# A change to a kernel

A Trainium2 kernel in raw Bass. Each change is traced through the code before it is run; then its result is given, and at the end why.

## The inputs

From the reference program:

~~~python
D_MODEL = 1024
BATCH = 1
SEQ = 512
DEPTH = 2
GRID_W = 64
CTX_LEN = 256
EPS = 1e-6
A_HEADS = 4
A_QK_DIM = 64
A_V_DIM = 2 * A_QK_DIM
B_HEADS = 8
B_HEAD_DIM = 64
A_Q_W = A_HEADS * 2 * A_QK_DIM
A_V_W = A_HEADS * A_V_DIM
B_W = B_HEADS * B_HEAD_DIM
ATTN_SPLITS = [A_Q_W, 2 * A_Q_W, 2 * A_Q_W + A_V_W, 2 * A_Q_W + A_V_W + B_W, 2 * A_Q_W + A_V_W + 2 * B_W]
ATTN_IN_W = 2 * A_Q_W + A_V_W + 3 * B_W
ATTN_OUT_W = A_V_W + B_W
Q_BLOCK = 128
NA_ROWS = 8
NA_COLS = 16
ROPE_BASE = 10000.0
CHUNK = 128
C_GROUPS = 8
C_WIDTH = D_MODEL
C_GROUP_W = C_WIDTH // C_GROUPS
PEER_HEADS = 8
N_KEYS = 128
N_EXPERTS = N_KEYS * N_KEYS
PEER_KEY_DIM = 256
PEER_HALF = PEER_KEY_DIM // 2
PEER_TOPK = 16
PEER_BLOCK = 128
N_ATTN_LAYERS = (DEPTH + 1) // 2
N_CHUNK_LAYERS = DEPTH // 2
kernel_name = "hybrid_diffattn_natten_chunkgmlp_peer_prefix"
_drawn_inputs = setup_inputs
def setup_inputs(seed: int = 0) -> dict:
    key = jax.random.key(seed)
    ks = jax.random.split(key, 26)
    D = D_MODEL
    La, Lc = N_ATTN_LAYERS, N_CHUNK_LAYERS
    def nrm(k, shape, s):
        return jax.random.normal(k, shape, jnp.float32) * s
    return {
        "x": nrm(ks[0], (BATCH, SEQ, D), 1.0),
        "c": nrm(ks[1], (BATCH, D), 1.0),
        "ctx": nrm(ks[2], (BATCH, CTX_LEN, D), 1.0),
        "c_ctx": nrm(ks[3], (D,), 1.0),
        "w_mod": nrm(ks[4], (DEPTH, D, 6 * D), D ** -0.5),
        "b_mod": nrm(ks[5], (DEPTH, 6 * D), 0.02),
        "attn_w_in": nrm(ks[6], (La, D, ATTN_IN_W), D ** -0.5),
        "attn_w_out": nrm(ks[7], (La, ATTN_OUT_W, D), ATTN_OUT_W ** -0.5),
        "lambda_q1": nrm(ks[8], (La, A_QK_DIM), 0.1),
        "lambda_k1": nrm(ks[9], (La, A_QK_DIM), 0.1),
        "lambda_q2": nrm(ks[10], (La, A_QK_DIM), 0.1),
        "lambda_k2": nrm(ks[11], (La, A_QK_DIM), 0.1),
        "subln_g": 1.0 + nrm(ks[12], (La, A_V_DIM), 0.05),
        "na_rpb": nrm(ks[13], (La, B_HEADS, 2 * NA_ROWS - 1, 2 * NA_COLS - 1), 0.5),
        "chunk_w_in": nrm(ks[14], (Lc, D, 2 * C_WIDTH), D ** -0.5),
        "chunk_b_in": nrm(ks[15], (Lc, 2 * C_WIDTH), 0.02),
        "chunk_ln_g": 1.0 + nrm(ks[16], (Lc, C_WIDTH), 0.05),
        "chunk_ln_b": nrm(ks[17], (Lc, C_WIDTH), 0.02),
        "chunk_w_s": nrm(ks[18], (Lc, C_GROUPS, CHUNK, CHUNK), CHUNK ** -0.5),
        "chunk_b_s": 1.0 + nrm(ks[19], (Lc, C_GROUPS, CHUNK), 0.05),
        "chunk_w_out": nrm(ks[20], (Lc, C_WIDTH, D), C_WIDTH ** -0.5),
        "peer_w_query": nrm(ks[21], (DEPTH, D, PEER_HEADS * PEER_KEY_DIM), D ** -0.5),
        "peer_sub_keys": nrm(ks[22], (DEPTH, PEER_HEADS, 2, N_KEYS, PEER_HALF), PEER_HALF ** -0.5),
        "peer_u": nrm(ks[23], (DEPTH, N_EXPERTS, D), D ** -0.5),
        "peer_v": nrm(ks[24], (DEPTH, N_EXPERTS, D), PEER_HEADS ** -0.5),
        "final_norm_g": 1.0 + nrm(ks[25], (D,), 0.05),
    }
def setup_inputs(seed=0):
    import zlib
    import numpy as np
    out = dict(_drawn_inputs(seed))
    spreads = {}
    factors = {'lambda_k1': 5.891, 'lambda_q2': 6.397, 'chunk_b_in': 3.39, 'chunk_ln_b': 4.607}
    for name, (base, spread) in spreads.items():
        noise = np.random.default_rng([zlib.crc32(name.encode()), seed]).standard_normal(out[name].shape)
        drawn = base * np.exp(spread * noise) if base else spread * noise
        out[name] = jnp.asarray(drawn.astype(out[name].dtype))
    for name, factor in factors.items():
        out[name] = (out[name] * factor).astype(out[name].dtype)
    return out
~~~

## The kernel

This version passes the check below. Parts that the changes do not touch are left out, as marked.

~~~python
import math
from contextlib import ExitStack
import numpy as np
import concourse.bass as bass
from concourse import mybir
F32 = mybir.dt.float32
F32R = mybir.dt.float32r
BF16 = mybir.dt.bfloat16
U32 = mybir.dt.uint32
ACT = mybir.ActivationFunctionType
ALU = mybir.AluOpType
AX = mybir.AxisListType.X
P = 128
D = 1024
KT = D // P
T = 512
TT = T // P
TC = 256
TK = T + TC
KK = TK // P
CW = 512
NMOD = 6 * D // CW
GRID_W = 64
NA_ROWS, NA_COLS = 8, 16
HA, HB, DH = 4, 8, 64
QK_SCALE = DH ** -0.5
LAM_INIT = 0.8 - 0.6 * math.exp(-0.3 * 0)
EPS = 1e-6
PH, NKEY, TOPK = 8, 128, 16
HP = 2 * PH
NE = NKEY * NKEY
DEPTH = 2
NEG = -3.0e38
MASKED = -1.0e30
RING = 3
# ... lines 36 to 48 left out
FULL, SHORT = 4, 4
NCAND = FULL * TOPK + (TOPK - FULL) * SHORT
BASE = 17408
def at_least(eng, sem, value):
    if isinstance(value, int) and value <= 0:
        return
    eng.wait_ge(sem, value)
class Chain:
    def __init__(self, eng, sem, start=0):
        self.eng, self.sem, self.n = eng, sem, start
# ... lines 59 to 62 left out
def backbone(nc, a, out):
    with ExitStack() as ctx:
        def sb(name, kib, shape, dt=F32):
            return nc.alloc_sbuf_tensor_at(name, shape, dt, offset=BASE + int(kib * 1024))
        def sem(name):
            return ctx.enter_context(nc.semaphore(name))
        hT = sb("hT", 0, [P, KT, T])
        mods = sb("mods", 16, [P, DEPTH, 6 * KT, 2])
        ones = sb("ones", 16.75, [P, P])
        ident = sb("ident", 17.25, [P, P])
# ... lines 73 to 83 left out
        lamv = sb("lamv", 22.25, [P, 8])
# ... lines 85 to 91 left out
        ring = [sb(f"ring{n}", 134 + 16 * n, [P, KT, CW]) for n in range(RING + 1)]
# ... lines 93 to 97 left out
        xc = sb("xc", 40, [P, KT, TC])
        ctxT = sb("ctxT", 48, [P, KT, TC])
        qaT = sb("qaT", 56, [P, HA, T])
        kaT = sb("kaT", 64, [P, HA, TK])
        qbT = sb("qbT", 76, [P, HB // 2, T])
        kbT = sb("kbT", 84, [P, HB // 2, TK])
        va = sb("va", 96, [P, KK, CW])
        vb = sb("vb", 108, [P, KK, CW])
        cosT = sb("cosT", 120, [P, T])
        sinT = sb("sinT", 122, [P, T])
        ropein = sb("ropein", 124, [P, 2, T])
        rot = sb("rot", 132, [P, P])
# ... lines 110 to 122 stand in the diff
        rz = sb("rz", 200.75, [P, 64])
        nlr = sb("nlr", 201, [P, 16])
        lng = sb("lng", 40, [P, D])
        lnb = sb("lnb", 44, [P, D])
        bsb = sb("bsb", 48, [P, KT, P])
        wsT = sb("wsT", 52, [P, KT, P])
        bvrow = sb("bvrow", 56, [1, D])
# ... lines 130 to 133 left out
        vsb = sb("vsb", 72, [P, TT, D])
# ... lines 135 to 143 left out
        ring_lo = [sb(f"ring_lo{n}", 134 + 16 * n, [P, KT, CW], F32R) for n in range(RING + 1)]
        ohi = sb("ohi", 56, [P, KT, T], F32R)
# ... lines 146 to 177 left out
        Vraw = [sb(f"Vraw{n}", at, [P, D]) for n, at in enumerate((108, 112, 84))]
        Vhi = [sb(f"Vhi{n}", at, [P, D], F32R) for n, at in enumerate((116, 120, 88))]
        Vlo = [sb(f"Vlo{n}", at, [P, D], F32R) for n, at in enumerate((124, 128, 92))]
        act = [sb(f"act{n}", at, [P, T]) for n, at in enumerate((132, 80, 82, 72))]
        Gin = [sb(f"Gin{n}", at, [P, NCHT, NGRP, CHT]) for n, at in enumerate((198, 96))]
        Hf = [sb(f"Hf{n}", 24 + 2 * n, [P, T]) for n in range(2)]
        Hhi = [sb(f"Hhi{n}", 28 + 2 * n, [P, T], F32R) for n in range(3)]
        Hlo = [sb(f"Hlo{n}", 34 + 2 * n, [P, T], F32R) for n in range(3)]
# ... lines 186 to 193 stand in the diff
                  + [("gate_out", 0, c) for c in range(NOUT)] + [("query", 1, c) for c in range(NQ)])
        W_IN = 0
        W_OUT = NIN
# ... lines 197 to 200 left out
        NFIRST = 2 * D // CW
        NCH = DEPTH * NMOD
        slot_of, landed_by, before = [], [], []
        taken = [[] for _ in range(RING + 1)]
        for n, (kind, layer, c) in enumerate(chunks):
# ... lines 206 to 210 left out
        slots = [ring[k] for k in slot_of]
# ... lines 212 to 221 left out
        for c, (name, dst) in enumerate((("rope", qaT), ("rope", kaT), ("v", va), ("copy", qbT), ("copy", kbT),
                                         ("v", vb))):
# ... lines 224 to 238 left out
        modall_in = [sem(f"modall_in{c}") for c in range(2 * D // CW)]
# ... lines 240 to 254 left out
        oms_ready = sem("oms_ready")
        orms_ready = sem("orms_ready")
# ... lines 257 to 266 left out
        bias_in = [sem(f"bias_in{n}") for n in range(2)]
        score_mm = sem("score_mm")
        nmax_ready = sem("nmax_ready")
        exp_done = sem("exp_done")
        probs_ready = sem("probs_ready")
        probsT_mm = sem("probsT_mm")
        probsT_ready = sem("probsT_ready")
        av_mm = sem("av_mm")
        o_out = sem("o_out")
        osq_ready = sem("osq_ready")
        osum_mm = sem("osum_mm")
        o_normed = sem("o_normed")
# ... lines 279 to 284 left out
        S_ready = sem("S_ready")
        gate_logits = sem("gate_logits")
        gate_exp = sem("gate_exp")
# ... lines 288 to 294 stand in the diff
        G_mm = sem("G_mm")
        G_out = sem("G_out")
        G_stored = [sem(f"G_stored{n}") for n in range(2)]
# ... lines 298 to 300 left out
        mix_hi = sem("mix_hi")
        mix_split = sem("mix_split")
        mix_used = sem("mix_used")
        o_hi = sem("o_hi")
# ... lines 305 to 333 left out
        mlanded = [16 * (1 + sum(mslot[w] == mslot[m] for w in range(NH1, m))) for m in range(2 * NCH)]
        MOD_AT = [1 + i * (len(in_jobs) - 5) // (NCH - NFIRST) for i in range(NCH - NFIRST)]
        units = []
# ... lines 337 to 351 stand in the diff
        SQ = [sq0, sq0, sq, sq, sq, sq]
        RINV = [rinv, rinvc, rinv, rinv, rinv, rinv]
        NORM_BANK = [6, 6, 0, 2, 0, 2]
# ... lines 355 to 360 stand in the diff
            return slot_of[MIX[i // KT][0]]
        def mix_read(i):
            g, k = i // KT, i % KT
            return (mix_used, g * (KT - 1) + k + 1) if k < KT - 1 else MIX[g][1:]
        NW = HP + NT
        def query_tile(layer, n):
            return slot_of[W_Q[layer] + n // 4], slice(n % 4 * P, n % 4 * P + P)
        def pair_of(m):
            return m // 2 % 3, slice(m % 2 * P, m % 2 * P + P)
        def up_bank(m):
            return ps[:, m % 2, :]
        def hot_bank(half):
            return ps[:, 2 + half % 4, :]
# ... lines 374 to 393 left out
        def _(sp):
            sp.dma_start(cond[:, :, :], a["cond"]).then_inc(consts_in, 16)
            sp.dma_start(bmod[:, :, :], a["b_mod"]).then_inc(consts_in, 16)
            sp.dma_start(ones[:, :], a["ones"]).then_inc(consts_in, 16)
# ... lines 398 to 406 left out
            for c in range(NFIRST):
# ... lines 408 to 410 left out
                if c == 0:
                    for dst, name in ((cosT, "cosT"), (sinT, "sinT"), (rot, "rot"), (lamin, "lam"),
                                      (sublg, "subln_g")):
                        sp.dma_start(dst[tuple(slice(None) for _ in dst.shape)], a[name]).then_inc(tab_in, 16)
                if c >= 2:
                    load_chunk(W_IN + c - 2)
            for dst, name in ((ident, "ident"), (iota, "iota"), (iota16, "iota16"), (iota8, "iota8"),
                              (fing, "final_g"), (bu, "bu"), (mask, "mask"), (ones_row, "ones_row")):
                sp.dma_start(dst[tuple(slice(None) for _ in dst.shape)], a[name]).then_inc(tab_in, 16)
# ... lines 420 to 431 left out
                       for m in range(NH1, 2 * NCH)]
            for _, what, n in sorted(events):
# ... lines 434 to 447 stand in the diff
            load_chunk(W_Q0 + 1)
            def load_V(layer, m):
# ... lines 450 to 473 left out
            def peer_loads(layer):
                def load_U(pair):
                    if pair >= 3:
                        sp.wait_ge(up_mm, layer * NT + 2 * (pair - 2))
                    sp.dma_start(Uraw[pair % 3][:, :, :], a["UT"][layer, pair]).then_inc(U_in[pair % 3], 16)
# ... lines 479 to 528 left out
        def _(act_e):
# ... lines 530 to 535 left out
            def stats(n, while_summed=None):
                src, width, dst, layer, sh, sc, who = NORMS[n]
                for k in range(KT):
# ... lines 539 to 543 left out
                    nc.scalar.activation(SQ[n][:, k % 2, 0:width], src[:, k, :], ACT.Square).then_inc(sq_ready, 1)
# ... lines 545 to 547 left out
                nc.scalar.activation(RINV[n][:, 0:width], RINV[n][:, 0:width], ACT.Sqrt).then_inc(rms_ready, 1)
            def shift(n):
                src, width, dst, layer, sh, sc, who = NORMS[n]
                for k in range(KT):
                    act_e.wait_ge(x_scaled, n * KT + k + 1)
                    to = SPLIT_AS[n][0] if n in SPLIT_AS else dst
                    nc.scalar.activation(to[:, k, :], dst[:, k, :], ACT.Identity,
                                         bias=mods[:, layer, sh + k, who:who + 1]).then_inc(x_ready, 1)
            def split_mix(i0, i1):
                for i in range(i0, i1):
                    n = MIX[i // KT][0]
                    if i % KT == 0:
# ... lines 560 to 566 stand in the diff
            stats(1)
            act_e.wait_ge(mod_ready, 1)
            shift(0)
            shift(1)
            for j, (kind, bank, dst, rope, _, _) in enumerate(in_jobs):
                act_e.wait_ge(proj_mm, j + 1)
                if kind == "copy":
                    nc.scalar.copy(dst, bank).then_inc(proj_out, 1)
                else:
                    at_least(act_e, rope_out, rope - 1)
# ... lines 577 to 613 stand in the diff
                slot, cols = query_tile(layer, n)
                if n % 4 == 0:
# ... lines 616 to 618 left out
                nc.scalar.copy(Uhi[n % 3][:, :, :], ring[slot][:, :, cols]).then_inc(U_hi, 1)
# ... lines 620 to 622 left out
            def peer_route(layer):
# ... lines 624 to 628 left out
                def split_U(m):
                    slot, cols = pair_of(m)
                    act_e.wait_ge(U_in[slot], 16 * sum(w % 3 == slot for w in range(m // 2 + 1))
# ... lines 632 to 636 left out
                    nc.scalar.copy(Uhi[(HP + m) % 3][:, :, :], Uraw[slot][:, :, cols]).then_inc(U_hi, 1)
                split_query(layer, 2)
                for n in range(HP):
# ... lines 640 to 642 left out
                    nc.scalar.copy(qT[n % 2][:, :], ps[:, 2 + n % 2, :]).then_inc(q_out, 1)
# ... lines 644 to 668 left out
                for m in range(NT):
# ... lines 670 to 674 left out
                    if m in EXP_AT:
                        r = EXP_AT[m]
                        act_e.wait_ge(gate_logits, layer * TT + r + 1)
                        nc.scalar.activation(pick[r][:, 3, :, :], pick[r][:, 3, :, :], ACT.Exp).then_inc(gate_exp, 1)
# ... lines 679 to 685 left out
            def split_V(layer, m):
                act_e.wait_ge(V_in[m % 3], 16 * sum(w % 3 == m % 3 for w in range(m + 1))
# ... lines 688 to 690 left out
                nc.scalar.copy(Vhi[m % 3][:, :], Vraw[m % 3][:, :]).then_inc(V_hi, 1)
# ... lines 692 to 699 left out
            def u_out(c):
                for f in range(4 * c, 4 * c + 4):
                    act_e.wait_ge(u_mm, f + 1)
                    nc.scalar.activation(uT[:, f, :], ps[:, f, :], ACT.Gelu_apprx_tanh,
                                         bias=bu[:, f:f + 1]).then_inc(u_gelu, 1)
# ... lines 705 to 714 left out
            nc.scalar.activation(rstd[:, 0, :], rstd[:, 0, :], ACT.Sqrt).then_inc(std_ready, 1)
# ... lines 716 to 720 left out
            for k in range(KT):
                act_e.wait_ge(y_ready, k + 1)
                nc.scalar.copy(yhi[:, k, :], yT[:, k, :]).then_inc(y_hi, 1)
# ... lines 724 to 729 left out
        def _(pe):
            def chunk_landed(n):
                pe.wait_ge(w_in[slot_of[n]], landed_by[n])
            def modulation(i):
# ... lines 734 to 740 left out
                mm.then_inc(mod_mm, 1)
            def modulation_by_rows(i):
# ... lines 743 to 747 left out
                mm.then_inc(mod_mm, 1)
# ... lines 749 to 769 left out
            for j, (kind, bank, _, rope, c, operands) in enumerate(in_jobs):
# ... lines 771 to 780 left out
                for k in range(KT):
# ... lines 782 to 784 left out
                    mm = nc.tensor.matmul(bank, w, x, start=(k == 0), stop=(k == KT - 1))
                mm.then_inc(proj_mm, 1)
                if j >= 1 and in_jobs[j - 1][0] == "rope":
                    rotate(in_jobs[j - 1][3])
                for i, at in enumerate(MOD_AT):
                    if at == j - 2:
                        modulation(NFIRST + i)
            pe.wait_ge(proj_out, sum(job[0] == "copy" for job in in_jobs))
# ... lines 793 to 844 stand in the diff
                    pe.wait_ge(ready, count + k + 1)
                    for j in range(4):
                        bank = ps[:, g % 2 * 4 + j, :]
                        for i, (w, x) in enumerate(tile(g, k, j)):
                            mm = nc.tensor.matmul(bank, w, x, start=(k == 0 and i == 0),
                                                  stop=(k == KT - 1 and i == 2 and bias is None))
                        if k == KT - 1:
                            if bias is not None:
                                mm = bias(g, bank)
                            mm.then_inc(sem, 1)
                    if k < KT - 1:
                        mm.then_inc(mix_used, 1)
# ... lines 857 to 864 stand in the diff
                    rows = slice(j * P, j * P + P)
                    whi, wlo = mixhi_of(g * KT + k)[:, :], ring_lo[mix_slot(g * KT)][:, k, :]
                    return (hi[:, k, rows], whi), (lo[:, k, rows], whi), (hi[:, k, rows], wlo)
# ... lines 868 to 871 left out
            def peer_route(layer):
                def key_scores(n):
                    i = layer * HP + n
                    pe.wait_ge(q_out, i + 1)
                    at_least(pe, S_ready, i - 1)
                    for r in range(TT):
                        mm = nc.tensor.matmul(ps[:, 4 + n % 2, r * P:(r + 1) * P], qT[n % 2][:, r * P:(r + 1) * P],
                                              keysT[:, n, :], start=True, stop=True)
                    mm.then_inc(score_done, 1)
                pe.wait_ge(keys_in, 16 * (layer + 1))
                for n in range(HP):
# ... lines 883 to 885 left out
                    slot, cols = query_tile(layer, n)
                    for k in range(KT):
                        if n == 0:
                            pe.wait_ge(x_split, 2 * layer * KT + k + 1)
                        hi, lo = Uhi[n % 3][:, k, :], ring_lo[slot][:, k, cols]
                        for j, (w, x) in enumerate(((hi, xhi), (hi, xlo), (lo, xhi))):
                            mm = nc.tensor.matmul(ps[:, 2 + n % 2, :], w, x[:, k, :],
                                                  start=(k == 0 and j == 0), stop=(k == KT - 1 and j == 2))
                    mm.then_inc(q_mm, 1)
# ... lines 895 to 897 left out
                def turn_picks(r):
# ... lines 899 to 904 left out
                    mm.then_inc(pickT_mm, 1)
                def up(m):
# ... lines 907 to 918 left out
                    mm.then_inc(up_mm, 1)
                def gate_weights(b):
                    n = layer * TT * NB + b
                    pe.wait_ge(hot_ready, n + 1)
                    for i in range(2):
# ... lines 924 to 930 left out
                        mm.then_inc(G_mm, 1)
# ... lines 932 to 937 left out
            def peer_dense(layer):
                pe.wait_ge(G_out, (layer + 1) * T // 4)
                pe.wait_ge(pickT_out, (layer + 1) * TT)
                for m in range(NT):
# ... lines 942 to 944 left out
                    for d in range(KT):
# ... lines 946 to 951 left out
                        if m == NT - 1:
                            mm.then_inc(dn_last, 1)
                    if m < NT - 1:
                        mm.then_inc(dn_mm, 1)
# ... lines 956 to 969 left out
            for g in range(KT):
                at_least(pe, y_ready, g - 1)
                for tt in range(TT):
                    mm = nc.tensor.matmul(ps[:, 4 + g % 2, tt * P:(tt + 1) * P], vsb[:, tt, g * P:(g + 1) * P],
                                          wsT[:, g, :], start=True, stop=True)
                mm.then_inc(sv_mm, 1)
# ... lines 976 to 984 left out
        def _(pool):
            def mix_rest(i0, i1):
# ... lines 987 to 993 stand in the diff
                    pool.wait_ge(U_hi, layer * NW + n + 1)
                    slot, cols = query_tile(layer, n)
                    nc.gpsimd.tensor_tensor(ring_lo[slot][:, :, cols], ring[slot][:, :, cols],
                                            Uhi[n % 3][:, :, :].bitcast(F32), ALU.subtract).then_inc(U_split, 1)
                for m in range(REST_AT):
                    pool.wait_ge(U_hi, layer * NW + HP + m + 1)
                    slot, cols = pair_of(m)
                    nc.gpsimd.tensor_tensor(Ulo[slot][:, :, cols], Uraw[slot][:, :, cols],
# ... lines 1002 to 1013 left out
        def _(dve):
# ... lines 1015 to 1030 left out
            def stats(n):
# ... lines 1032 to 1036 left out
                nc.vector.reciprocal(inv[:, 0:width], inv[:, 0:width]).then_inc(rinv_ready, 1)
# ... lines 1038 to 1055 left out
            def sum_chunk(i):
# ... lines 1057 to 1071 left out
                dve.sem_inc(macc_ready, 1)
# ... lines 1073 to 1076 left out
            dve.sem_inc(mod_ready, 1)
# ... lines 1078 to 1082 left out
            nc.vector.tensor_scalar(subg8[:, :], sublg[:, :], 1.0 - LAM_INIT, None, ALU.mult).then_inc(lam_sum, 1)
            for j, (kind, _, dst, rope, _, _) in enumerate(in_jobs):
# ... lines 1085 to 1088 left out
                if kind != "rope":
                    continue
                dve.wait_ge(rope_raw, rope + 1)
                at_least(dve, rope_out, rope)
                step(nc.vector.tensor_tensor(ropetmp[:, 0, :], ropein[:, rope % 2, :], cosT[:, :], ALU.mult))
                dve.wait_ge(rope_mm, rope + 1)
                step(nc.vector.tensor_tensor(ropetmp[:, 1, :], ps[:, 4 + rope % 2, :], sinT[:, :], ALU.mult))
                nc.vector.tensor_tensor(dst, ropetmp[:, 0, :], ropetmp[:, 1, :], ALU.add).then_inc(rope_out, 1)
            modulation(0, g1, 6 * KT, 1)
            modulation(1, 0, 6 * KT, 1)
            dve.wait_ge(rope_out, 2 * HA)
# ... lines 1100 to 1185 stand in the diff
                    nc.vector.scalar_tensor_tensor(out=hT[:, f, :], in0=ps[:, f, :],
                                                   scalar=mods[:, layer, g1 + f, 0:1], in1=hT[:, f, :],
                                                   op0=ALU.mult, op1=ALU.add).then_inc(h_added, 1)
# ... lines 1189 to 1191 left out
            def peer_route(layer):
                def picks(r):
                    chosen = pick[r]
                    carry_wait()
                    def top16(rows, vals, ids, src):
                        for i in rows:
                            last = nc.vector.max(vals(i)[:, 0:8], src(i))
                        step(last)
                        carry_wait()
                        for i in rows:
                            last = nc.vector.max_index(ids(i)[:, 0:8], vals(i)[:, 0:8], src(i))
                        step(last)
                        carry_wait()
                        for i in rows:
                            last = nc.vector.match_replace(src(i), vals(i)[:, 0:8], src(i), NEG)
                        step(last)
                        carry_wait()
                        for i in rows:
                            last = nc.vector.max(vals(i)[:, 8:16], src(i))
                        step(last)
                        carry_wait()
                        for i in rows:
                            last = nc.vector.max_index(ids(i)[:, 8:16], vals(i)[:, 8:16], src(i))
# ... lines 1215 to 1275 left out
                def one_hots(r):
# ... lines 1277 to 1288 left out
                    for half in range(2):
# ... lines 1290 to 1305 left out
                        for q in range(NB // 2):
# ... lines 1307 to 1322 left out
                            last.then_inc(hot_ready, 1)
# ... lines 1324 to 1418 left out
    mask = np.where((key >= first) & (key < first + NA_COLS), 0.0, MASKED).astype(f)
# ... lines 1420 to 1468 left out
~~~

## The check

Each version is built for the chip and then run in the instruction-level simulator with its race detector on. The run must end, and the outputs must be finite and agree with the reference within bounds. A version can fail by a data race, a semaphore race, a deadlock, NaN or inf, wrong values, a read of memory that it has not written, or a refusal by the build. The simulator fills memory that was never written with NaN and refuses most reads of bytes that still belong to an earlier tile.

## Change 1, to the kernel above

~~~diff
--- before.py
+++ after.py
@@ -110,13 +110,13 @@
         mask = sb("mask", 132.5, [P, GRID_W])
         ropetmp = sb("ropetmp", 198, [P, 2, T])
         oT = sb("oT", 24, [P, KT, T])
-        btab = sb("btab", 40, [P, 2, 16, GRID_W])
-        osq = sb("osq", 48, [P, T])
-        orinv = sb("orinv", 50, [P, T])
+        btab = [sb(f"btab{n}", at, [P, 2, 16, GRID_W]) for n, at in enumerate((40, 174))]
+        osq = sb("osq", 54, [P, 2, P])
+        oms = sb("oms", 166, [P, HA, T])
         Ebuf = sb("Ebuf", 182, [P, 4, TK])
-        ATbuf = sb("ATbuf", 120, [P, 2, TK])
-        Abuf = sb("Abuf", 126, [P, 2, TK])
-        Sbuf = sb("Sbuf", 194, [P, 2, TK])
+        ATbuf = [sb(f"ATbuf{n}", at, [P, 2 * TK]) for n, at in enumerate((120, 48))]
+        Abuf = [sb(f"Abuf{n}", at, [P, 2 * TK]) for n, at in enumerate((126, 194))]
+        mxc = sb("mxc", 201.25, [P, 2, 2])
         mx = sb("mx", 200, [P, 64])
         nmx = sb("nmx", 200.25, [P, 64])
         zs = sb("zs", 200.5, [P, 64])
@@ -186,8 +186,12 @@
         G_dram = nc.dram_tensor("G_scratch", (DEPTH, NCHT, P, NKEY, CHT), F32, kind="Internal").ap()
         act_dram = nc.dram_tensor("act_scratch", (DEPTH, NT, P, T), F32, kind="Internal").ap()
         ps = ctx.enter_context(nc.psum_tensor("ps", [P, 8, T], F32))
-        def wide(pair):
-            return ps[:, 2 * pair:2 * pair + 2, :].rearrange("p b n -> p (b n)")
+        def scores_of(u):
+            b = 3 * (u % 2)
+            return ps[:, b:b + 3, :].rearrange("p b n -> p (b n)").rearrange("p (m k) -> p m k", m=2)
+        turned = ps[:, 6, :]
+        o_bank = ps[:, 7, 0:P]
+        osum_bank = ps[:, 7, P:2 * P]
         NIN, NOUT, NQ, NGI = 6, 2, 4, 4
         chunks = ([("attn_in", 0, c) for c in range(NIN)] + [("attn_out", 0, c) for c in range(NOUT)]
                   + [("query", 0, c) for c in range(NQ)] + [("gate_in", 0, c) for c in range(NGI)]
@@ -288,7 +292,7 @@
         pick_ready = sem("pick_ready")
         pickT_out = sem("pickT_out")
         bias_used = sem("bias_used")
-        near_read = sem("near_read")
+        bank_shared = sem("bank_shared")
         H_step = sem("H_step")
         pickT_mm = sem("pickT_mm")
         hot_ready = sem("hot_ready")
@@ -337,15 +341,20 @@
         for h in range(HA):
             for qt in range(TT):
                 units.append(("diff", h, qt))
-        for h in range(HB):
+        for h in range(HB // 2):
             for qt in range(TT):
                 units.append(("near", h, qt))
-        job_of = []
-        njobs = 0
-        for kind, h, qt in units:
-            job_of.append(njobs)
-            njobs += 2 if kind == "diff" else 1
+        NU = len(units)
         HEAD_END = HA * TT
+        K_ORDER = [HA, 0, 1, HA + 1, 2, 3, HA + 2, HA + 3]
+        SPLIT_AT = {22: 2, 24: 1, 26: 2, 28: 1, 30: 1}
+        NORM_AT = {21: 0, 23: 1, 25: 2, 27: 3}
+        def maps(u):
+            return 1 if units[u][0] == "diff" else 2
+        def pieces(u):
+            return ((0, 4), (4, KK)) if maps(u) == 1 else ((0, 4), (4, 8), (8, 2 * KK))
+        def turned_before(u):
+            return sum(len(pieces(w)) for w in range(max(u, 0)))
         sh1, sc1, g1, sh2, sc2, g2 = [KT * n for n in range(6)]
         NORMS = [(hT, T, xm, 0, sh1, sc1, 0), (ctxT, TC, xc, 0, sh1, sc1, 1), (hT, T, xm, 0, sh2, sc2, 0),
                  (hT, T, xm, 1, sh1, sc1, 0), (hT, T, xm, 1, sh2, sc2, 0), (hT, T, xm, None, None, None, 0)]
@@ -355,6 +364,8 @@
         SPLIT_AS = {2: (xhi, xlo), 3: (ghi, glo), 4: (xhi, xlo)}
         MIX = [(W_OUT, h_mm, 4), (W_OUT + 1, h_mm, KT), (W_GIN, v_mm, TT), (W_GIN + 1, v_mm, 2 * TT),
                (W_GIN + 2, u_mm, 4), (W_GIN + 3, u_mm, KT), (W_GOUT, h_mm, KT + 4), (W_GOUT + 1, h_mm, 2 * KT)]
+        def mix_row(i):
+            return K_ORDER[i % KT] if i < 2 * KT else i % KT
         def mixhi_of(i):
             return mixhi[0 if i < 2 * KT else 1][i % 4]
         def mix_slot(i):
@@ -434,14 +445,15 @@
                 (load_chunk if what == "chunk" else load_mod_half)(n)
             for n in range(W_OUT, W_OUT + NOUT):
                 load_chunk(n)
-            for h in range(HB):
+            for h in range(HB // 2):
                 if h < 2:
                     sp.wait_ge(proj_mm, len(in_jobs))
                 else:
                     sp.wait_ge(bias_used, h - 1)
-                sp.dma_start(btab[:, h % 2, :, :], a["btab"][h]).then_inc(bias_in[h % 2], 16)
+                sp.dma_start(btab[h % 2][:, :, :, :], a["btab"][2 * h:2 * h + 2].rearrange("h p s k -> p h s k")
+                             ).then_inc(bias_in[h % 2], 16)
+            sp.wait_ge(mix_used, 1)
             load_chunk(W_Q0 + 2)
-            sp.wait_ge(mix_used, 1)
             load_chunk(W_Q0 + 3)
             sp.dma_start(keysT[:, :, :], a["keysT"][0]).then_inc(keys_in, 16)
             load_chunk(W_Q0)
@@ -560,7 +572,7 @@
                         act_e.wait_ge(w_in[slot_of[n]], landed_by[n])
                     if i >= 4:
                         act_e.wait_ge(*mix_read(i - 4))
-                    nc.scalar.copy(mixhi_of(i)[:, :], slots[n][:, i % KT, :]).then_inc(mix_hi, 1)
+                    nc.scalar.copy(mixhi_of(i)[:, :], slots[n][:, mix_row(i), :]).then_inc(mix_hi, 1)
             act_e.wait_ge(h_in, 16)
             stats(0)
             act_e.wait_ge(ctx_in, 16)
@@ -577,37 +589,57 @@
                     nc.scalar.copy(ropein[:, rope % 2, :], bank).then_inc(rope_raw, 1)
             act_e.wait_ge(lam_sum, 1)
             nc.scalar.activation(lamv[:, 2:4], lamv[:, 0:2], ACT.Exp).then_inc(lam_exp, 1)
-            def evac_probsT(u):
-                act_e.wait_ge(probsT_mm, u + 1)
-                at_least(act_e, av_mm, u - 1)
-                nc.scalar.copy(ATbuf[:, u % 2, :], wide(2)[:, 0:TK]).then_inc(probsT_ready, 1)
-            def finish(u):
-                evac_probsT(u)
+            def exps(u, m):
+                j = 2 * u + m
+                if m == 0:
+                    act_e.wait_ge(nmax_ready, u + 1)
+                    at_least(act_e, probs_ready, u - 1)
+                nc.scalar.activation(Ebuf[:, j % 4, :], scores_of(u)[:, m, :], ACT.Exp, bias=nmx[:, j:j + 1],
+                                     scale=QK_SCALE, accum_out=zs[:, j:j + 1]).then_inc(exp_done, 1)
+            def probsT_out(u, n):
+                b0, b1 = pieces(u)[n]
+                act_e.wait_ge(probsT_mm, turned_before(u) + n + 1)
+                if n == 0:
+                    at_least(act_e, av_mm, u - 1)
+                nc.scalar.copy(ATbuf[u % 2][:, b0 * P:b1 * P], turned[:, 0:(b1 - b0) * P]).then_inc(probsT_ready, 1)
+            def outputs(u):
                 kind, h, qt = units[u]
-                if kind == "diff" and qt == TT - 1:
-                    act_e.wait_ge(oms_ready, h + 1)
-                    nc.scalar.activation(osq[:, :], osq[:, :], ACT.Sqrt).then_inc(orms_ready, 1)
-            for u, (kind, h, qt) in enumerate(units):
-                j = job_of[u]
-                for m in range(2 if kind == "diff" else 1):
-                    act_e.wait_ge(nmax_ready, j + m + 1)
-                    first_over = [w for w in range(u) if job_of[w] <= j + m - 4]
-                    if first_over:
-                        act_e.wait_ge(probs_ready, first_over[-1] + 1)
-                    src = wide((j + m) % 2)[:, 0:TK] if kind == "diff" else Sbuf[:, (j + m) % 2, :]
-                    nc.scalar.activation(Ebuf[:, (j + m) % 4, :], src, ACT.Exp, bias=nmx[:, j + m:j + m + 1],
-                                         scale=QK_SCALE if kind == "diff" else 1.0,
-                                         accum_out=zs[:, j + m:j + m + 1]).then_inc(exp_done, 1)
-                if u >= 2:
-                    finish(u - 2)
-            act_e.wait_ge(av_mm, HEAD_END)
-            split_mix(0, 4)
-            finish(len(units) - 2)
-            finish(len(units) - 1)
-            act_e.wait_ge(o_normed, HA)
-            act_e.wait_ge(o_out, len(units))
-            for k in range(KT):
-                nc.scalar.copy(ohi[:, k, :], oT[:, k, :]).then_inc(o_hi, 1)
+                act_e.wait_ge(av_mm, u + 1)
+                f = h if kind == "diff" else HA + h
+                nc.scalar.copy(oT[:, f, qt * P:(qt + 1) * P], o_bank).then_inc(o_out, 1)
+                if kind == "diff":
+                    at_least(act_e, osum_mm, u - 1)
+                    nc.scalar.activation(osq[:, u % 2, :], o_bank, ACT.Square).then_inc(osq_ready, 1)
+            done_rows = 0
+            def split_rows(n):
+                for k in K_ORDER[n:n + 1]:
+                    if k < HA:
+                        act_e.wait_ge(o_normed, k + 1)
+                    else:
+                        act_e.wait_ge(o_out, HEAD_END + (k - HA + 1) * TT)
+                    nc.scalar.copy(ohi[:, k, :], oT[:, k, :]).then_inc(o_hi, 1)
+            exps(0, 0)
+            exps(0, 1)
+            for u in range(NU + 1):
+                for n in range(2):
+                    if u + 1 < NU:
+                        exps(u + 1, n)
+                    if u < NU:
+                        probsT_out(u, n)
+                if u >= 1:
+                    outputs(u - 1)
+                if u < NU and maps(u) == 2:
+                    probsT_out(u, 2)
+                if u == HEAD_END + 3:
+                    act_e.wait_ge(oms_ready, HEAD_END)
+                    nc.scalar.activation(oms[:, :, :], oms[:, :, :], ACT.Sqrt).then_inc(orms_ready, 1)
+                for _ in range(SPLIT_AT.get(u, 0)):
+                    split_rows(done_rows)
+                    done_rows += 1
+                if u == NU - 3:
+                    act_e.wait_ge(av_mm, HEAD_END)
+                    split_mix(0, 4)
+            split_rows(KT - 1)
             split_mix(4, 2 * KT)
             def split_query(layer, n):
                 w = W_Q[layer] + n // 4
@@ -793,52 +825,59 @@
             pe.wait_ge(rope_out, 2 * HA)
             def scores(u):
                 kind, h, qt = units[u]
-                for m in range(2 if kind == "diff" else 1):
-                    j = job_of[u] + m
-                    if j - 2 < 2 * HEAD_END:
-                        at_least(pe, exp_done, j - 1)
-                    else:
-                        pe.wait_ge(near_read, j - 1 - 2 * HEAD_END)
-                    if kind == "diff":
-                        q, kx, f, lo = qaT, kaT, h, DH * m
-                    else:
-                        q, kx, f, lo = qbT, kbT, h // 2, DH * (h % 2)
-                    for c0, c1 in ((0, T), (T, TK)):
-                        mm = nc.tensor.matmul(wide(j % 2)[:, c0:c1], q[lo:lo + DH, f, qt * P:(qt + 1) * P],
-                                              kx[lo:lo + DH, f, c0:c1], start=True, stop=True)
-                    mm.then_inc(score_mm, 1)
+                at_least(pe, exp_done, 2 * (u - 1))
+                q, kx = (qaT, kaT) if kind == "diff" else (qbT, kbT)
+                for m, c0, c1 in ((0, 0, T), (1, 0, TC), (1, TC, TK), (0, T, TK)):
+                    lo = DH * m
+                    if (m, c1) == (0, TK):
+                        pe.wait_ge(bank_shared, u + 1)
+                    mm = nc.tensor.matmul(scores_of(u)[:, m, c0:c1], q[lo:lo + DH, h, qt * P:(qt + 1) * P],
+                                          kx[lo:lo + DH, h, c0:c1], start=True, stop=True)
+                    if (m, c0) == (1, 0):
+                        mm.then_inc(bank_shared, 1)
+                mm.then_inc(score_mm, 1)
+            def turn(u, n):
+                b0, b1 = pieces(u)[n]
+                pe.wait_ge(probs_ready, u + 1)
+                at_least(pe, probsT_ready, turned_before(u) + n)
+                for b in range(b0, b1):
+                    mm = nc.tensor.transpose(turned[:, (b - b0) * P:(b - b0 + 1) * P],
+                                             Abuf[u % 2][:, b * P:(b + 1) * P], ident[:, :])
+                mm.then_inc(probsT_mm, 1)
             def av(u):
                 kind, h, qt = units[u]
-                pe.wait_ge(probsT_ready, u + 1)
+                pe.wait_ge(probsT_ready, turned_before(u + 1))
                 at_least(pe, o_out, u)
+                at_least(pe, oms_ready, min(u, HEAD_END))
                 for kt in range(KK):
-                    if kind == "diff":
-                        dst, v = ps[:, 6, qt * P:(qt + 1) * P], va[:, kt, h * P:(h + 1) * P]
-                    else:
-                        lo = DH * (h % 2)
-                        dst, v = ps[lo:lo + DH, 6, qt * P:(qt + 1) * P], vb[:, kt, h * DH:(h + 1) * DH]
-                    mm = nc.tensor.matmul(dst, v, ATbuf[:, u % 2, kt * P:(kt + 1) * P],
-                                          start=(kt == 0), stop=(kt == KK - 1))
+                    for m in range(maps(u)):
+                        if kind == "diff":
+                            to, v = o_bank, va[:, kt, h * P:(h + 1) * P]
+                        else:
+                            to, v = o_bank[m * DH:(m + 1) * DH, :], vb[:, kt, (2 * h + m) * DH:(2 * h + m + 1) * DH]
+                        b = m * KK + kt
+                        mm = nc.tensor.matmul(to, v, ATbuf[u % 2][:, b * P:(b + 1) * P],
+                                              start=(kt == 0), stop=(kt == KK - 1))
                 mm.then_inc(av_mm, 1)
-                if kind == "diff" and qt == TT - 1:
-                    pe.wait_ge(osq_ready, h + 1)
-                    nc.tensor.matmul(ps[:, 6, :], ones[:, :], osq[:, :], start=True, stop=True).then_inc(osum_mm, 1)
-                    pe.wait_ge(oms_ready, h + 1)
+            def square_sum(u):
+                pe.wait_ge(osq_ready, u + 1)
+                nc.tensor.matmul(osum_bank, ones[:, :], osq[:, u % 2, :], start=True, stop=True).then_inc(osum_mm, 1)
             scores(0)
-            for u in range(len(units) + 2):
-                if u + 1 < len(units):
+            for u in range(NU + 1):
+                if 2 <= u and u - 2 < HEAD_END:
+                    square_sum(u - 2)
+                if u < NU:
+                    turn(u, 0)
+                if u + 1 < NU:
                     scores(u + 1)
-                if 1 <= u <= len(units):
-                    pe.wait_ge(probs_ready, u)
-                    at_least(pe, probsT_ready, u - 1)
-                    for kt in range(KK):
-                        mm = nc.tensor.transpose(wide(2)[:, kt * P:(kt + 1) * P],
-                                                 Abuf[:, (u - 1) % 2, kt * P:(kt + 1) * P], ident[:, :])
-                    mm.then_inc(probsT_mm, 1)
-                if u >= 2:
-                    av(u - 2)
-            pe.wait_ge(o_out, len(units))
-            pe.wait_ge(o_normed, HA)
+                if u < NU:
+                    turn(u, 1)
+                if u >= 1:
+                    av(u - 1)
+                if u < NU and maps(u) == 2:
+                    turn(u, 2)
+            pe.wait_ge(o_out, NU)
+            pe.wait_ge(oms_ready, HEAD_END)
             def mix_products(g, ready, count, tile, sem, bias=None):
                 for k in range(KT):
                     pe.wait_ge(mix_split, g * KT + k + 1)
@@ -857,8 +896,9 @@
             def weights_still(hi, lo):
                 def tile(g, k, j):
                     cols = slice(j * P, j * P + P)
-                    whi, wlo = mixhi_of(g * KT + k)[:, cols], ring_lo[mix_slot(g * KT)][:, k, cols]
-                    return (whi, hi[:, k, :]), (whi, lo[:, k, :]), (wlo, hi[:, k, :])
+                    r = mix_row(g * KT + k)
+                    whi, wlo = mixhi_of(g * KT + k)[:, cols], ring_lo[mix_slot(g * KT)][:, r, cols]
+                    return (whi, hi[:, r, :]), (whi, lo[:, r, :]), (wlo, hi[:, r, :])
                 return tile
             def tokens_still(hi, lo):
                 def tile(g, k, j):
@@ -987,7 +1027,7 @@
                 for i in range(i0, i1):
                     pool.wait_ge(mix_hi, i + 1)
                     n = mix_slot(i)
-                    nc.gpsimd.tensor_tensor(ring_lo[n][:, i % KT, :], ring[n][:, i % KT, :],
+                    nc.gpsimd.tensor_tensor(ring_lo[n][:, mix_row(i), :], ring[n][:, mix_row(i), :],
                                             mixhi_of(i)[:, :].bitcast(F32), ALU.subtract).then_inc(mix_split, 1)
             def peer_rests(layer):
                 for n in range(HP):
@@ -1100,86 +1140,80 @@
             dve.wait_ge(lam_exp, 1)
             step(nc.vector.tensor_tensor(lamv[:, 4:5], lamv[:, 3:4], lamv[:, 2:3], ALU.subtract))
             step(nc.vector.tensor_scalar(lamv[:, 5:6], lamv[:, 4:5], -LAM_INIT, None, ALU.add))
+            step(nc.vector.tensor_scalar(mask[:, :], mask[:, :], 1.0 / QK_SCALE, None, ALU.mult))
             def maxima(u):
                 kind, h, qt = units[u]
-                for m in range(2 if kind == "diff" else 1):
-                    j = job_of[u] + m
-                    if kind == "near" and qt == 0:
-                        dve.wait_ge(bias_in[h % 2], 16 * (h // 2 + 1))
-                        step(nc.vector.tensor_tensor(btab[:, h % 2, :, :], btab[:, h % 2, :, :],
-                                                     mask[:, :].unsqueeze(1).to_broadcast([P, 16, GRID_W]), ALU.add))
-                    dve.wait_ge(score_mm, j + 1)
-                    if kind == "diff":
-                        step(nc.vector.tensor_reduce(mx[:, j:j + 1], wide(j % 2)[:, 0:TK], AX, ALU.max))
-                        nc.vector.tensor_scalar(nmx[:, j:j + 1], mx[:, j:j + 1], -QK_SCALE, None,
-                                                ALU.mult).then_inc(nmax_ready, 1)
-                        continue
-                    dve.wait_ge(exp_done, j - 1)
+                j = 2 * u
+                if kind == "near" and qt == 0:
+                    dve.wait_ge(bias_in[h % 2], 16 * (h // 2 + 1))
+                    table = btab[h % 2][:, :, :, :].rearrange("p h s k -> p (h s) k")
+                    step(nc.vector.scalar_tensor_tensor(out=table, in0=table, scalar=1.0 / QK_SCALE,
+                                                        in1=mask[:, :].unsqueeze(1).to_broadcast([P, 32, GRID_W]),
+                                                        op0=ALU.mult, op1=ALU.add))
+                dve.wait_ge(score_mm, u + 1)
+                if kind == "diff":
+                    step(nc.vector.tensor_reduce(mx[:, j:j + 2], scores_of(u), AX, ALU.max))
+                else:
+                    step(nc.vector.tensor_reduce(mxc[:, u % 2, :], scores_of(u)[:, :, T:TK], AX, ALU.max))
                     row = NA_ROWS - 1 - 2 * qt
-                    bias = nc.vector.scalar_tensor_tensor(
-                        out=Sbuf[:, j % 2, 0:T], in0=wide(j % 2)[:, 0:T], scalar=QK_SCALE,
-                        in1=btab[:, h % 2, row:row + NA_ROWS, :].rearrange("p r c -> p (r c)"),
-                        op0=ALU.mult, op1=ALU.add)
+                    for m in range(2):
+                        near = scores_of(u)[:, m, 0:T]
+                        last = nc.vector.tensor_tensor_reduce(
+                            out=near, in0=near,
+                            in1=btab[h % 2][:, m, row:row + NA_ROWS, :].rearrange("p r c -> p (r c)"),
+                            scale=1.0, scalar=mxc[:, u % 2, m:m + 1], op0=ALU.add, op1=ALU.max,
+                            accum_out=mx[:, j + m:j + m + 1])
+                    step(last)
                     if qt == TT - 1:
-                        bias.then_inc(bias_used, 1)
-                    nc.vector.tensor_scalar(Sbuf[:, j % 2, T:TK], wide(j % 2)[:, T:TK], QK_SCALE, None, ALU.mult
-                                            ).then_inc(near_read, 1)
-                    dve.wait_ge(near_read, j + 1 - 2 * HEAD_END)
-                    step(nc.vector.tensor_reduce(mx[:, j:j + 1], Sbuf[:, j % 2, :], AX, ALU.max))
-                    nc.vector.tensor_scalar(nmx[:, j:j + 1], mx[:, j:j + 1], -1.0, None,
-                                            ALU.mult).then_inc(nmax_ready, 1)
+                        dve.sem_inc(bias_used, 1)
+                nc.vector.tensor_scalar(nmx[:, j:j + 2], mx[:, j:j + 2], -QK_SCALE, None,
+                                        ALU.mult).then_inc(nmax_ready, 1)
             def probabilities(u):
                 kind, h, qt = units[u]
-                j = job_of[u]
-                n = 2 if kind == "diff" else 1
-                dve.wait_ge(exp_done, j + n)
-                step(nc.vector.reciprocal(rz[:, j:j + n], zs[:, j:j + n]))
-                at_least(dve, probsT_mm, u - 1)
-                dst = Abuf[:, u % 2, :]
+                j = 2 * u
+                dve.wait_ge(exp_done, j + 2)
+                step(nc.vector.reciprocal(rz[:, j:j + 2], zs[:, j:j + 2]))
+                at_least(dve, probsT_mm, turned_before(u - 1))
                 if kind == "diff":
-                    i = j // 2
-                    step(nc.vector.tensor_tensor(nlr[:, i:i + 1], rz[:, j + 1:j + 2], lamv[:, 5:6], ALU.mult))
-                    step(nc.vector.tensor_scalar(dst, Ebuf[:, (j + 1) % 4, :], nlr[:, i:i + 1], None, ALU.mult))
-                    nc.vector.scalar_tensor_tensor(out=dst, in0=Ebuf[:, j % 4, :], scalar=rz[:, j:j + 1], in1=dst,
-                                                   op0=ALU.mult, op1=ALU.add).then_inc(probs_ready, 1)
+                    to = Abuf[u % 2][:, 0:TK]
+                    step(nc.vector.tensor_tensor(nlr[:, u:u + 1], rz[:, j + 1:j + 2], lamv[:, 5:6], ALU.mult))
+                    step(nc.vector.tensor_scalar(to, Ebuf[:, (j + 1) % 4, :], nlr[:, u:u + 1], None, ALU.mult))
+                    last = nc.vector.scalar_tensor_tensor(out=to, in0=Ebuf[:, j % 4, :], scalar=rz[:, j:j + 1],
+                                                          in1=to, op0=ALU.mult, op1=ALU.add)
                 else:
-                    nc.vector.tensor_scalar(dst, Ebuf[:, j % 4, :], rz[:, j:j + 1], None,
-                                            ALU.mult).then_inc(probs_ready, 1)
-            def outputs(u):
+                    for m in range(2):
+                        last = nc.vector.tensor_scalar(Abuf[u % 2][:, m * TK:(m + 1) * TK], Ebuf[:, (j + m) % 4, :],
+                                                       rz[:, j + m:j + m + 1], None, ALU.mult)
+                last.then_inc(probs_ready, 1)
+            def mean_squares(u):
                 kind, h, qt = units[u]
-                cols = slice(qt * P, (qt + 1) * P)
-                dve.wait_ge(av_mm, u + 1)
-                if kind == "near":
-                    lo = DH * (h % 2)
-                    nc.vector.tensor_copy(oT[lo:lo + DH, HA + h // 2, cols], ps[lo:lo + DH, 6, cols]
-                                          ).then_inc(o_out, 1)
-                    return
-                nc.vector.tensor_copy(oT[:, h, cols], ps[:, 6, cols]).then_inc(o_out, 1)
-                if qt < TT - 1:
-                    return
-                dve.wait_ge(o_out, u + 1)
-                nc.vector.tensor_tensor(osq[:, :], oT[:, h, :], oT[:, h, :], ALU.mult).then_inc(osq_ready, 1)
-                dve.wait_ge(osum_mm, h + 1)
-                nc.vector.tensor_scalar(osq[:, :], ps[:, 6, :], float(D // P), EPS, ALU.mult, ALU.add
-                                        ).then_inc(oms_ready, 1)
-                dve.wait_ge(orms_ready, h + 1)
-                step(nc.vector.reciprocal(orinv[:, :], osq[:, :]))
+                dve.wait_ge(osum_mm, u + 1)
+                nc.vector.tensor_scalar(oms[:, h, qt * P:(qt + 1) * P], osum_bank, float(D // P), EPS,
+                                        ALU.mult, ALU.add).then_inc(oms_ready, 1)
+            def normed(h):
+                dve.wait_ge(orms_ready, 1)
+                step(nc.vector.reciprocal(oms[:, h, :], oms[:, h, :]))
                 nc.vector.scalar_tensor_tensor(out=oT[:, h, :], in0=oT[:, h, :], scalar=subg8[:, :],
-                                               in1=orinv[:, :], op0=ALU.mult, op1=ALU.mult).then_inc(o_normed, 1)
-                dve.wait_ge(o_normed, h + 1)
-            maxima(0)
-            for u in range(len(units)):
-                if u + 1 < len(units):
-                    maxima(u + 1)
-                probabilities(u)
-                if u >= 2:
-                    outputs(u - 2)
-            outputs(len(units) - 2)
-            outputs(len(units) - 1)
-            for k in range(KT):
-                dve.wait_ge(o_hi, k + 1)
+                                               in1=oms[:, h, :], op0=ALU.mult, op1=ALU.mult).then_inc(o_normed, 1)
+            def rest_of_rows(n):
+                k = K_ORDER[n]
+                dve.wait_ge(o_hi, n + 1)
                 nc.vector.tensor_tensor(olo[:, k, :], oT[:, k, :], ohi[:, k, :].bitcast(F32),
                                         ALU.subtract).then_inc(o_split, 1)
+            done_rows = 0
+            maxima(0)
+            for u in range(NU):
+                if u + 1 < NU:
+                    maxima(u + 1)
+                if 2 <= u and u - 2 < HEAD_END:
+                    mean_squares(u - 2)
+                probabilities(u)
+                if u in NORM_AT:
+                    normed(NORM_AT[u])
+                for _ in range(SPLIT_AT.get(u - 1, 0)):
+                    rest_of_rows(done_rows)
+                    done_rows += 1
+            rest_of_rows(KT - 1)
             def add_projection(layer):
                 for f in range(KT):
                     dve.wait_ge(h_mm, layer * KT + f + 1)
~~~

### Trace

1. Hunks in order.
   - SBUF: `btab` becomes two 8 KiB tiles at 40 and 174. `osq` moves to 54, `oms` (8 KiB) is new at 166, `ATbuf` and `Abuf` are 6 KiB pairs at 120/48 and 126/194, and `mxc` is at 201.25. `Sbuf` and `orinv` go.
   - PSUM: `scores_of(u)` takes banks 0-2 or 3-5, `turned` bank 6, `o_bank` and `osum_bank` bank 7.
   - Semaphores: `near_read` goes and `bank_shared` comes.
   - Tables: 16 diff units and 16 near units of two heads, so NU = 32; `K_ORDER`, `SPLIT_AT`, `NORM_AT`, `maps`, `pieces`, `turned_before` and `mix_row` are new.
   - SP: four paired bias loads, and the wait on `mix_used` moves ahead of `load_chunk(W_Q0 + 2)`.
   - ACT, PE, Pool, DVE: attention loops are rewritten and mix rows permuted.

2. SBUF overlaps. `ring[2]` covers 166-182, so `oms` and `btab[1]` lie in it; `ring[3]` covers 182-198, under `Ebuf` (182-194) and most of `Abuf[1]` (194-200). Could a weight load land on them? The bias loads for h = 0 and 1 wait `proj_mm` for all input jobs, and the query loads now follow `sp.wait_ge(mix_used, 1)`, which the PE signals only after `pe.wait_ge(o_out, NU)`. The `slot_of` assignment is left out, so the slot of `W_Q0 + 2` cannot be confirmed. The moved wait fits slot 2.

3. Small tiles. `mxc` takes 16 bytes at 201.25, after `nlr`, which ends 64 bytes past 201. The DVE writes it in the reduce over `[:, :, T:TK]` before `tensor_tensor_reduce` reads it, with `step` between. No unwritten read is visible there.

4. Score banks for u = 0. The 1536 columns split at 768. Matmul (0, 0, 512) fills bank 0, (1, 0, 256) fills columns 768-1023 in bank 1, (1, 256, 768) fills bank 2, and (0, 512, 768) fills columns 512-767 in bank 1. The two in bank 1 use rows 0-63 and 64-127, which are different row tiles; the Trainium skill's PSUM page says such writes to one bank must be kept apart by software. `pe.wait_ge(bank_shared, u + 1)` before the last one waits on the increment of (1, 0), so they are kept apart.

5. Bank 7. Can `av(u)` overwrite `o_bank` while ACT's `Square` still reads unit u-1? `o_out` is raised by the earlier copy, but `at_least(pe, oms_ready, min(u, HEAD_END))` needs `mean_squares(u-1)`, which needs `square_sum(u-1)`, which waits `osq_ready`. That chain covers both ACT's read and DVE's read of `osum_bank`. In near units the two maps write partitions 0-63 and 64-127, separate quadrants, so each one's `start` clears only its own bits.

6. `osq` reuse: unit u writes slot u % 2 after `osum_mm` reaches u-1, that is, after `square_sum(u-2)`. The slot is free by then.

7. Now the progress of the three queues, beginning with PE. Its printed order is `scores(0)`, then for u = 0: no `square_sum`, `turn(0, 0)`, `scores(1)`, `turn(0, 1)`. `scores(0)` ends in `mm.then_inc(score_mm, 1)`, so `score_mm` = 1 and `bank_shared` = 1. `turn(0, 0)` then opens with `pe.wait_ge(probs_ready, u + 1)`, a wait for `probs_ready` >= 1.

8. Who raises `probs_ready`? Only `last.then_inc(probs_ready, 1)` at the end of `probabilities(u)` on DVE. The DVE order is `maxima(0)`, then for u = 0: `maxima(u + 1)`, which is `maxima(1)`, then `probabilities(0)`. `maxima(0)` waits `score_mm` >= 1, which is met, and raises `nmax_ready` to 1. `maxima(1)` is a diff unit, so it skips the bias part and reaches `dve.wait_ge(score_mm, u + 1)` with u = 1: it needs `score_mm` >= 2.

9. Could `score_mm` reach 2 before `turn(0, 0)` ends? `scores` raises it once per unit, on the last of four matmuls; the earlier increment goes to `bank_shared`. The second increment comes from `scores(1)`, which stands after `turn(0, 0)` on the same PE stream. PE cannot pass its wait on `probs_ready`: the reorder window that the skill's TensorE page describes only pulls weight loads ahead, while matmuls keep program order, and in raw code the wait itself holds the stream.

10. Could DVE reach `probabilities(0)` first? It is later in DVE's stream than `maxima(1)`, whose wait holds at `score_mm` = 1. Values at the stop: `score_mm` 1, `nmax_ready` 1, `probs_ready` 0, `probsT_mm` 0. ACT runs `exps(0, 0)` and `exps(0, 1)`, giving `exp_done` 2, then stands in `exps(1, 0)` at `act_e.wait_ge(nmax_ready, 2)`, which needs `maxima(1)`. ACT can release neither side.

11. Does another engine help? SP waits on `bias_used` or later on `mix_used`, and Pool's `mix_rest` waits on `mix_hi`; none of them raises `score_mm` or `probs_ready`. The removed loop issued `scores(u + 1)` before the transposes of u-1, so DVE's `maxima(u + 1)` before `probabilities(u)` was served. The new loop puts `turn(u, 0)` of the same unit ahead of it. The cycle is PE `turn(0, 0)` -> DVE `probabilities(0)` -> DVE `maxima(1)` -> PE `scores(1)` -> PE `turn(0, 0)`.

12. Remaining places. `turned_before` gives 2 per diff unit and 3 per near unit, matching the `turn` calls; the trailing `SPLIT_AT` counts sum to 7, with `split_rows(KT - 1)` the eighth. The place of `olo` is left out, so its early writes from u = 23 stay unchecked. They lie beyond the stop.

13. Weighing. The cycle in steps 7-11 is met at the first attention unit, on every schedule and for any data, because each link is a fixed wait on an in-order stream. The unconfirmed matters (`slot_of`, `olo`) would only be reached later. The forecast is a deadlock, with PE holding on `probs_ready` >= 1 and DVE on `score_mm` >= 2.

Verdict before the run: it deadlocks (chance of passing: 3 in 100).

### Result

The version deadlocked.

~~~text
DeadlockException: Deadlock detected!
simulate(): machine quiescent with 59 timeline(s) still parked — deadlock:
  core 0 I-2275: parked on SemWait { wait: SyncWait { sync_type: semaphore, id: 143, ant_name: Some("nmax_ready"), wait_mode: sem_ge_imm, wait_value: Some(2), wait_reg: None }, receive_overhead_ns: 8 }
  core 0 I-27205: parked on SemWait { wait: SyncWait { sync_type: semaphore, id: 180, ant_name: Some("mix_hi"), wait_mode: sem_ge_imm, wait_value: Some(1), wait_reg: None }, receive_overhead_ns: 35 }
[cut]
~~~

## Trying a fix

Step 11 found the cycle. I-2275's `nmax_ready` 2 is the ACT wait of step 10; I-27205's `mix_hi` 1 is Pool's wait in step 11, a consequence. The message is cut before any PE or DVE line. `scores(u + 1)` must precede `turn(u, 0)`.

~~~diff
--- before.py
+++ after.py
@@ -867,8 +867,8 @@
                 if 2 <= u and u - 2 < HEAD_END:
                     square_sum(u - 2)
+                if u + 1 < NU:
+                    scores(u + 1)
                 if u < NU:
                     turn(u, 0)
-                if u + 1 < NU:
-                    scores(u + 1)
                 if u < NU:
                     turn(u, 1)
~~~

`scores(u + 1)` waits only for `exp_done` 2u, which unit u-1 supplies, so `maxima(u + 1)` and then `probabilities(u)` can run before `turn(u, 0)`. Score banks still alternate between 0-2 and 3-5. Later waits trace without a cycle. The remaining risks are what the stop hid: early `olo` rows over live tiles, the slot of `W_Q0 + 2`, and `tensor_tensor_reduce` in PSUM. A pass is more likely than not. Chance of passing: 77 in 100.

The patched version passed the check.

The run confirms that no wait cycle is left and that the outputs agree; the patched version was not run on a chip. It cures the fault by order alone and adds no wait. The words "waits only" above leave out one wait: `scores(u + 1)` also waits for `bank_shared` to reach u + 2, which its own second matmul raises, so that wait adds no link to another engine. It gives up one placement of the change: `scores(u + 1)` no longer stands between `turn(u, 0)` and `turn(u, 1)`, which wait for ACT's copy of `turned`. No run tested the other hunks alone.

## Why change 1 failed

The rule comes from the code: each engine meets its waits in stream order, so a result needed by an earlier wait cannot come from an instruction behind that wait. The TensorE page lets only weight loads be pulled ahead, so a chip would hang too (not run).

Before the change DVE also placed `maxima(u + 1)` before `probabilities(u)`. It was safe because PE issued `scores(u + 1)` before it waited for the probabilities of unit u-1.

The trace in hindsight. Steps 7 to 10 decided it, and they hold. Recounted: `SPLIT_AT` sums to 7, with two turns per diff unit and three per near unit.

Steps 2 and 12 rested on the left-out slot assignment and the left-out place of `olo`. The patch leaves both alone, and the simulator raised no objection to either in the patched version; that settles nothing about the chip. The runs showed no second fault.

To carry over. When a change reorders one engine's software-pipelined loop, walk the first trip on all engines: if a consumer asks for unit u+1 before it finishes unit u, the producer must issue u+1 before it waits on u's result.
